# A change to a kernel

A Trainium2 kernel in raw Bass. Each change is traced through the code before it is run; then its result is given, and at the end why.

## The inputs

From the reference program:

~~~python
D_MODEL = 1024
BATCH = 1
SEQ = 512
DEPTH = 2
GRID_W = 64
CTX_LEN = 256
N_EVEN = (DEPTH + 1) // 2
N_ODD = DEPTH // 2
RNN_WIDTH = D_MODEL // 2
LRU_HEADS = 8
LRU_HEAD_DIM = RNN_WIDTH // LRU_HEADS
LRU_CONV = 4
LRU_C = 8.0
LRU_A_MIN = 0.9
LRU_A_MAX = 0.999
HYENA_WIDTH = D_MODEL // 2
HYENA_ORDER = 2
HYENA_SHORT_CONV = 3
FILTER_EMB = 33
FILTER_HIDDEN = 64
HYENA_DECAY_TARGET = 1e-2
HYENA_FAST_PCT = 0.3
HYENA_SLOW_PCT = 1.5
HYENA_SHIFT = 0.05
IN_WIDTH = 2 * RNN_WIDTH + (HYENA_ORDER + 1) * HYENA_WIDTH
CONF_KERNEL = 31
N_EXPERTS = 16
EC_CAPACITY = 2
EXPERT_FF = 1024
N_MOD = 6
EPS = 1e-6
DEPTH_2 = 1
N_MIXERS = 4
MIX_WIDTH = 256
HEAD_DIM = 64
N_HEADS = 4
NORM_EPS = 1e-6
NEG_INF = -1e30
GDN_CONV = 4
GDN_CHUNK = 64
SG_CHUNK = 128
SG_GROUPS = 4
SG_GROUP_DIM = MIX_WIDTH // SG_GROUPS
RWKV_DECAY_RANK = 64
RWKV_A_RANK = 64
RWKV_GN_EPS = 64e-5
RW_WIDTH = 3 * MIX_WIDTH + RWKV_DECAY_RANK + RWKV_A_RANK
NSA_KV_DIM = HEAD_DIM
NSA_CMP_LEN = 32
NSA_SEL_BLOCK = 64
def setup_inputs(seed=0):
    out = dict(first_inputs(seed))
    for name, value in second_inputs(seed + 1).items():
        if name != "x":
            out[name + "_2"] = value
    return out
def setup_inputs(seed=0):
    import zlib
    import numpy as np
    out = dict(_drawn_inputs(seed))
    spreads = {}
    factors = {'conv_a_b': 2.772,
     'lru_br': 51.932,
     'lru_bi': 27.395,
     'conv_b_b': 6.671,
     'filt_freq': 2.904,
     'cf_b1': 8.0,
     'cf_dw_b': 7.293,
     'cf_ln_b': 8.0,
     'cf_b2': 8.0,
     'sg_ln_gain_2': 4.685,
     'sg_ln_bias_2': 32.819,
     'sg_b_s_2': 3.004,
     'rw_w_up_2': 3.293,
     'rw_a0_2': 5.545,
     'rw_k_k_2': 136.26,
     'rw_k_a_2': 3.283,
     'rw_gn_bias_2': 8.0,
     'nsa_cmp_pos_2': 4.99,
     'gdn_norm_2': 2.736,
     'rw_gn_gain_2': 2.978}
    for name, (base, spread) in spreads.items():
        noise = np.random.default_rng([zlib.crc32(name.encode()), seed]).standard_normal(out[name].shape)
        drawn = base * np.exp(spread * noise) if base else spread * noise
        out[name] = jnp.asarray(drawn.astype(out[name].dtype))
    for name, factor in factors.items():
        out[name] = (out[name] * factor).astype(out[name].dtype)
    return out
~~~

## The kernel

This version passes the check below. Parts that the changes do not touch are left out, as marked.

~~~python
import itertools
import math
import numpy as np
import concourse.bass as bass
from concourse import mybir
F32 = mybir.dt.float32
ALU = mybir.AluOpType
ACT = mybir.ActivationFunctionType
AXX = mybir.AxisListType.X
P = 128
T = 512
D = 1024
KD = D // P
# ... lines 14 to 26 left out
GRID_W = 64
# ... lines 28 to 39 left out
VEC = [("norm1_g", 16), ("norm2_g", 16), ("b_mod", 96), ("conv_a_w", 16), ("conv_a_b", 4),
# ... lines 41 to 53 left out
CONST = [("ident", 128), ("ones", 128), ("sign", 128), ("signs", 1), ("blk1", 128), ("i64", 64), ("strict", 64), ("incl", 64),
# ... lines 55 to 63 left out
def shape_constants():
# ... lines 65 to 70 left out
    put("ones", np.ones((P, P)))
# ... lines 72 to 104 left out
def head_constants():
    p, j = np.arange(P)[:, None], np.arange(32)[None, :]
    sums = [(j // 8 == i) * (j % 8 // 4 == p // 64) for i in range(4)]
    rows = [p % 32 == 8 * i + 4 * (np.arange(P)[None, :] // 64) for i in range(4)]
    return np.concatenate(sums + rows + [p // 32 == np.arange(4)[None, :]], 1).astype(np.float32)
# ... lines 110 to 135 left out
class Kernel:
    def __init__(self, nc, a, known):
        self.nc, self.a, self.known, self.counted = nc, a, known, {}
        self.sems, self.count = {}, {}
        sb = lambda name, shape: nc.alloc_sbuf_tensor(name, shape, F32)
# ... lines 141 to 147 left out
        self.MOD = sb("mods", [P, 2, 48, 2])
        self.SM = sb("small", [P, 64])
        self.mrow = sb("mod_rows", [P, 512])
        self.RT = self.mrow[:, :].rearrange("p (i t) -> p i t", t=P)
        self.RS = [self.R, self.SQ[:, 0, :]]
        self.GA = sb("gains", [P, 5, 8])
        self.cs = sb("cond", [P, KD, 32])
        self.LW = sb("lru_state", [P, 2, 4])
        self.SPL = sb("lru_rate", [P, 3, 8])
        self.bank = [nc.alloc_psum_tensor(f"bank{i}", [P, 512], F32) for i in range(8)]
        self.base = -(-nc.sbuf_base // 32) * 32
    def sem(self, name):
        if name not in self.sems:
            self.sems[name] = self.nc.alloc_semaphore(name)
            self.count[name] = 0
        return self.sems[name]
    def up(self, sem, name=None, step=1):
        s = self.sem(sem)
        self.count[sem] += step
        if name is not None:
            assert name not in self.counted, name
            self.counted[name] = (sem, self.count[sem])
        return s, step
    def at(self, name):
        sem, value = self.known[name] if self.known else ("vector", 1)
        return self.sem(sem), value
    def vec(self, ins, name=None):
        ins.then_inc(*self.up("vector", name))
        self.nc.vector.wait_ge(self.sems["vector"], self.count["vector"])
# ... lines 177 to 182 stand in the diff
        return self.nc.tensor.transpose(out, in_, self.con("ident", 0, n, 0, n))
    def here(self, name, engine):
        self.sem(engine)
        self.counted[f"{name}.{engine}"] = (engine, self.count[engine])
    def vector_of(self, name, i=0, n=1, parts=P):
        o = VOFF[name] + i
        return self.V[0:parts, o:o + n]
    def con(self, name, i=0, n=None, p0=0, p1=P):
        o = COFF[name] + i
        return self.C[p0:p1, o:o + (n if n is not None else dict(CONST)[name] - i)]
    def blocks(self, name, i):
        return self.a[name][i].rearrange("p (k c) -> p k c", c=P)
class Place:
    def __init__(self, nc, at):
        self.nc, self.next = nc, at
    def sb(self, name, shape):
        t = self.nc.alloc_sbuf_tensor_at(name, shape, F32, offset=self.next)
        self.next += -(-4 * math.prod(shape[1:]) // 32) * 32
        assert self.next <= self.nc.sbuf_usable_end, name
        return t
    def then(self):
        return Place(self.nc, self.next)
# ... lines 205 to 222 left out
def most_of(filler):
    for n in itertools.count():
# ... lines 225 to 227 left out
def strips_tensor(k, name, c, kd, src, b):
    t = k.nc.tensor
    t.wait_ge(*k.at(f"{name}.sq{c}"))
    for g in range(4):
        ins = k.mm(k.bank[b][32 * g:32 * g + 32, 0:P], k.con("ones", 0, 32), src[:, g * P:(g + 1) * P], c == 0, c == kd - 1)
    ins.then_inc(*k.up("tensor", f"{name}.sum{c}"))
def square_scalar(k, name, c, dst, src, ready, scale=1.0):
    k.nc.scalar.wait_ge(*k.at(ready))
    k.act(k.nc.scalar.activation(dst, src, ACT.Square, scale=scale), f"{name}.sq{c}")
def root_table_scalar(k):
    k.act(k.nc.scalar.activation(k.SM[:, 63:64], k.con("ones", 0, 1), ACT.Sqrt))
# ... lines 239 to 245 left out
def apart_vector(k, name, i=0, rows=None, strip="strip"):
    rows = k.RT[:, i, :] if rows is None else rows
    k.vec(k.nc.vector.tensor_tensor(fm3(k.RS[i][:, :], 4), rows.unsqueeze(1).broadcast_to([P, 4, P]),
                                    k.con(strip).unsqueeze(2).broadcast_to([P, 4, P]), ALU.mult), f"{name}.strips")
# ... lines 250 to 253 left out
def spread_tensor(k, name, b, i=0):
    t = k.nc.tensor
    t.wait_ge(*k.at(f"{name}.strips"))
    k.mm(k.bank[b][:, :], k.con("ones"), k.RS[i][:, :]).then_inc(*k.up("tensor", f"{name}.spread"))
# ... lines 258 to 261 left out
        k.vec(v.scalar_tensor_tensor(out=dst(c), in0=src(c), scalar=k.GA[:, slot, c:c + 1], in1=k.bank[b][:, :],
                                     op0=ALU.mult, op1=ALU.mult), f"{name}.scaled{c}")
def rms_tensor(k, name, kd, n, b=7):
    for c in range(kd):
        k.nc.tensor.wait_ge(*k.at(f"{name}.sq{c}"))
        k.mm(k.bank[b][:, 0:n], k.con("ones"), k.SQ[:, c % 2, 0:n], c == 0, c == kd - 1).then_inc(
            *k.up("tensor", f"{name}.sum{c}"))
        yield
def all_steps(stream):
    for _ in stream:
        pass
def modulate_scalar(k, name, shift, dst):
    for c in range(KD):
        k.nc.scalar.wait_ge(*k.at(f"{name}.scaled{c}"))
        k.act(k.nc.scalar.activation(dst(c), dst(c), ACT.Identity, bias=shift(c)), f"{name}.shifted{c}")
def gain_vector(k, slot, norm, off, layer, scale_chunk, r=0):
    v = k.nc.vector
    k.vec(v.tensor_scalar(k.GA[:, slot, :], k.MOD[:, layer, scale_chunk:scale_chunk + 8, r], 1.0, None, ALU.add))
    k.vec(v.tensor_tensor(k.GA[:, slot, :], k.GA[:, slot, :], k.vector_of(norm, off, 8), ALU.mult))
def project_sync(k, name, sources, free=(None, None)):
    all_steps(project_steps(k, name, sources, free))
# ... lines 283 to 380 left out
    def add(x, y, e, done=None):
# ... lines 382 to 407 left out
def dwconv_vector(k, dst, src, n, wname, w0, stride, ntap, lead, bname=None, b0=0, name=None):
    v, last = k.nc.vector, [j for j in range(ntap) if j != lead][-1]
    bias = None if bname is None else k.vector_of(bname, b0)
    if bias is None:
        k.vec(v.tensor_scalar(dst[:, 0:n], src[:, 0:n], k.vector_of(wname, w0 + lead * stride), None, ALU.mult))
    else:
        k.vec(v.tensor_scalar(dst[:, 0:n], src[:, 0:n], k.vector_of(wname, w0 + lead * stride), bias, ALU.mult, ALU.add))
    for j in range(ntap):
        d = j - lead
        if d:
            lo, hi = max(0, -d), min(n, n - d)
            k.vec(v.scalar_tensor_tensor(out=dst[:, lo:hi], in0=src[:, lo + d:hi + d], scalar=k.vector_of(wname, w0 + j * stride),
                                         in1=dst[:, lo:hi], op0=ALU.mult, op1=ALU.add), name if j == last else None)
# ... lines 421 to 434 left out
        k.vec(v.scalar_tensor_tensor(out=tmp3, in0=tmp3, scalar=1.0 / d, in1=tmp2, op0=ALU.add, op1=ALU.mult))
    k.vec(v.scalar_tensor_tensor(out=tmp, in0=tmp3, scalar=1.0, in1=tmp, op0=ALU.add, op1=ALU.mult))
    k.vec(v.tensor_scalar(x, x, 0.0, None, ALU.max))
    k.vec(v.scalar_tensor_tensor(out=x, in0=tmp, scalar=2.0, in1=x, op0=ALU.mult, op1=ALU.add), f"{name}.softplus")
def softplus_scalar(k, name, x, tmp):
# ... lines 440 to 442 left out
    k.act(s.activation(tmp, tmp, ACT.Exp, scale=-1.0), f"{name}.exp")
ROWS = [(layer, n) for layer in range(2) for n in range(24)]
NEARLY = 4 * KD
def adaln_sync(k, wm, lo, hi, free=()):
    p, slots = k.nc.sync, wm.shape[1]
    for n in range(lo, hi):
        layer, j = ROWS[n]
        if n - slots >= lo:
            p.wait_ge(*k.at(f"ad.row{n - slots}"))
        elif n - lo < len(free):
            p.wait_ge(*k.at(free[n - lo]))
        src = k.a["w_mod"][layer].rearrange("(k p) c -> k p c", p=P)[j % KD][:, (j // KD) * 2048:(j // KD + 1) * 2048]
        p.dma_start(wm[:, (n - lo) % slots, :], src).then_inc(*k.up(f"wm{lo}_{(n - lo) % slots}", f"ad.w{n}", 16))
        yield
def adaln_tensor(k, wm, cs, lo, hi, rows):
    t, slots = k.nc.tensor, wm.shape[1]
    for n in range(lo, hi):
        g, c = n // KD, n % KD
        t.wait_ge(*k.at(f"ad.w{n}"))
        if c == 0 and g >= 2:
            t.wait_ge(*k.at(f"ad.mods{g - 2}"))
        for q in range(4):
            ins = k.mm(k.bank[4 + g % 2][32 * q:32 * q + 32, :], cs[:, c, :], wm[:, (n - lo) % slots, 512 * q:512 * q + 512],
                       c == 0, c == KD - 1)
        ins.then_inc(*k.up("tensor", f"ad.row{n}"))
        if c == 4 and n > lo + KD:
            turned_tensor(k, g - 1, rows)
        yield
    turned_tensor(k, hi // KD - 1, rows)
    yield
def turned_tensor(k, g, rows):
    k.nc.tensor.wait_ge(*k.at("consts"))
    k.nc.tensor.wait_ge(*k.at(f"ad.rows{g}"))
    for j in range(4):
        ins = k.turn(k.bank[4 + g % 2][:, j * P:(j + 1) * P], rows[:, j * P:(j + 1) * P])
    ins.then_inc(*k.up("tensor", f"ad.turned{g}"))
def adaln_vector(k, lo, hi):
    v = k.nc.vector
    for n in range(lo, hi):
        g, c = n // KD, n % KD
        if c == 6 and n > lo + KD:
            mods_vector(k, g - 1)
        if c == KD - 1:
            rows_vector(k, g, k.mrow)
        yield
    mods_vector(k, hi // KD - 1)
    yield
def rows_vector(k, g, rows):
    k.nc.vector.wait_ge(*k.at(f"ad.row{KD * g + KD - 1}"))
    k.vec(k.nc.vector.tensor_copy(rows[:, :], k.bank[4 + g % 2][:, :]), f"ad.rows{g}")
def mods_vector(k, g):
    v, layer, i = k.nc.vector, g // 3, g % 3
    v.wait_ge(*k.at(f"ad.turned{g}"))
    turned = k.bank[4 + g % 2][:, :].rearrange("p (j q r) -> p q j r", q=4, r=32)
    bias = k.vector_of("b_mod", 48 * layer + 16 * i, 16).rearrange("p (q j) -> p q j", q=4)
# ... lines 498 to 503 stand in the diff
class Filters:
    def __init__(self, at):
        self.wm = at.sb("wmod", [P, 3, 2048])
        self.w3 = at.sb("filt_w3", [P, 4, RW])
# ... lines 508 to 517 left out
class Mixer:
    def __init__(self, k):
        at = Place(k.nc, k.base)
        self.kf = at.sb("spectrum", [P, 2, 9, RW])
        self.gw = at.sb("lru_w", [P, 16, P])
        self.filters = Filters(at.then())
        late = at.then()
        self.fw = late.sb("dft", [P, 2, 2 * T])
        self.inv = late.sb("idft", [P, 8, T // 2])
        self.pr = late.sb("proj", [P, 20, T])
        lru = late.then()
        self.slot = lru.sb("lru_slots", [P, 2, 2, 3, T])
        more = lru.then()
# ... lines 531 to 536 stand in the diff
        k.mixed = lru.next
        top = Place(k.nc, (k.nc.sbuf_usable_end - 4 * (KD * TC + TC)) // 32 * 32)
        self.xc = top.sb("ctx", [P, KD, TC])
        self.rc = top.sb("ctx_rms", [P, TC])
        self.ra = k.SQ[:, :, :].rearrange("p s (c t) -> p (s c) t", c=2)
        self.wm = k.X[:, :, :].rearrange("p (s c) t -> p s (c t)", s=2)
# ... lines 543 to 557 left out
def filter_hidden_tensor(k, f, layer):
    t = k.nc.tensor
    t.wait_ge(*k.at(f"sp.w{layer + 1}"))
    if layer:
# ... lines 562 to 566 left out
def zeros_tensor(k, m, count):
    for _ in range(count):
        k.mm(k.bank[7][:, :], m.gw[:, 0, :], m.gw[:, 4:8, :].rearrange("p a b -> p (a b)"))
def opening_tensor(k, m, f, first, second):
    t = k.nc.tensor
    t.wait_ge(*k.at("lru.clear"))
    zeros_tensor(k, m, 1)
    filter_hidden_tensor(k, f, 0)
    t.wait_ge(*k.at("cond"))
# ... lines 576 to 586 left out
    all_steps(rms_tensor(k, "rc", KD, TC, 7))
    next(first)
    all_steps(taps)
    t.wait_ge(*k.at("sp.row0"))
    for c, _ in enumerate(rms_tensor(k, "rx", KD, T, 6)):
# ... lines 592 to 594 left out
    for j, _ in enumerate(bins_tensor(k, f, 0)):
        if j == 1:
            all_steps(first)
        if j in (3, 5, 7, 8):
            next(second)
    for _ in taps_tensor(k, f, 1):
# ... lines 601 to 603 left out
    t, bank = k.nc.tensor, k.bank
# ... lines 605 to 620 left out
def bins_tensor(k, f, o):
    t, bank = k.nc.tensor, k.bank
    t.wait_ge(*k.at(f"sp.parts{o}.1"))
    for j in range(9):
# ... lines 625 to 627 left out
        if j < 8:
# ... lines 629 to 631 left out
            if j < 2:
                ins = k.mm(b[:, :], k.con("sign", 0, P, 0, 1), f.edge[:, :], False, True)
        else:
            for n in range(2):
                k.mm(b[0:1, :], k.con("signs"), f.parts[:, 0, n, :], n == 0, False)
            ins = k.mm(b[0:1, :], k.con("ones", 0, 1, 0, 1), f.edge[:, :], False, True)
        ins.then_inc(*k.up("tensor", f"sp.bins{o}.{j}"))
        yield
def sine_vector(k, ps, layer, dst, name):
    v, f = k.nc.vector, k.vector_of(f"filt_freq{layer}", parts=FHID)
    k.vec(v.tensor_scalar(dst, ps, k.vector_of(f"filt_b{layer + 1}", parts=FHID), f, ALU.add, ALU.mult))
# ... lines 643 to 646 left out
    k.vec(v.scalar_tensor_tensor(out=dst, in0=q, scalar=-c1, in1=dst, op0=ALU.mult, op1=ALU.add))
    k.vec(v.scalar_tensor_tensor(out=dst, in0=q, scalar=-(2 * math.pi - c1), in1=dst, op0=ALU.mult, op1=ALU.add))
    k.vec(v.tensor_scalar(dst, dst, 3.1415925, -3.1415925, ALU.min, ALU.max), name)
def opening_vector(k, m, f):
    v, bank, SPL = k.nc.vector, k.bank, k.SPL
    k.vec(v.memset(k.cs[:, :, :], 0.0), "cond.clear")
    k.vec(v.memset(f.w3[FHID:P, :, :], 0.0), "sp.clear")
    k.vec(v.memset(m.gw[:, :, :], 0.0), "lru.clear")
    k.vec(v.memset(f.hid[FHID:P, 1, :], 0.0))
    k.vec(v.memset(f.hid[FHID:FHID + 1, 1, :], 1.0), "sp.ones")
    v.wait_ge(*k.at("vecs"))
    k.vec(v.tensor_scalar(SPL[:, 0, :], k.vector_of("lru_lam", 0, 8), -1.0, None, ALU.mult), "rate.in")
# ... lines 659 to 675 left out
    all_steps(taps)
    inverse_vector(k, "rc", TC, m.rc)
    mean_vector(k, "rx", KD, T, k.R, 6)
    rows_vector(k, 0, k.mrow)
# ... lines 680 to 687 left out
    all_steps(taps_vector(k, f, 1))
# ... lines 689 to 700 left out
    v, bank, q, parts = k.nc.vector, k.bank, f.q, f.parts
# ... lines 702 to 719 left out
    k.vec(k.nc.vector.scalar_tensor_tensor(out=dst, in0=src, scalar=k.GA[:, slot, c:c + 1], in1=r, op0=ALU.mult, op1=ALU.mult),
          f"{name}.scaled{c}")
def opening_scalar(k, m, f):
# ... lines 723 to 725 left out
    s.wait_ge(*k.at("cond.clear"))
# ... lines 727 to 782 left out
        ins = k.mm(k.bank[b][:, :], k.W[:, n % 2, c, :], k.H[:, c, :], c == 0, c == KD - 1)
# ... lines 784 to 790 left out
        ins = k.mm(k.bank[6][:, 0:TC], k.W[:, n % 2, c, :], m.xc[:, c, :], c == 0, c == KD - 1)
# ... lines 792 to 797 left out
def unit_tensor(k, m, u):
    t, bank = k.nc.tensor, k.bank
    c, n, x, _, _ = unit_of(m, u)
# ... lines 801 to 806 left out
def unit_scalar(k, m, u):
    s, bank = k.nc.scalar, k.bank
# ... lines 809 to 812 left out
    for d in range(2):
        k.act(s.activation(tmp[:, d, :], bank[2 * d][:, 0:n], ACT.Sigmoid, bias=k.vector_of("lru_br", d * KR + c)))
        k.act(s.activation(q[:, d, 1, :], bank[2 * d + 1][:, 0:n], ACT.Sigmoid, bias=k.vector_of("lru_bi", d * KR + c)),
              f"lu{u}.gates" if d else None)
    for d in range(2):
        j = d * KR + c
        k.act(s.activation(q[:, d, 0, :], tmp[:, d, :], ACT.Tanh, scale=k.SPL[:, 1, j:j + 1]))
        k.act(s.activation(tmp[:, d, :], tmp[:, d, :], ACT.Exp, scale=k.SPL[:, 2, j:j + 1]))
    for d in range(2):
        k.act(s.activation(q[:, d, 2, :], q[:, d, 0, :], ACT.Sqrt, scale=-1.0), f"lu{u}.root{d}")
# ... lines 823 to 827 left out
    k.vec(v.scalar_tensor_tensor(out=s, in0=a, scalar=1.0, in1=s, op0=ALU.add, op1=ALU.mult))
    k.vec(v.scalar_tensor_tensor(out=h, in0=a, scalar=1.0, in1=h, op0=ALU.add, op1=ALU.mult))
# ... lines 830 to 846 left out
def hyena_turn_tensor(k, m, o):
    t, bank = k.nc.tensor, k.bank
# ... lines 849 to 855 left out
    ins.then_inc(*k.up("tensor", f"hy{o}.turned"))
def hyena_turn_scalar(k, m, o):
    k.nc.scalar.wait_ge(*k.at(f"hy{o}.turned"))
# ... lines 859 to 862 left out
    t, bank = k.nc.tensor, k.bank
# ... lines 864 to 874 left out
    v, bank, kf, sd = k.nc.vector, k.bank, m.kf, m.sd
# ... lines 876 to 888 left out
    t, bank = k.nc.tensor, k.bank
# ... lines 890 to 897 left out
def hyena_out_vector(k, m, o, c):
    v, z, b = k.nc.vector, m.pr[:, 8 + c, :], k.bank[c]
    front, back = z[:, 0:T // 2], z[:, T - 1:T // 2 - 1:-1]
    bias = k.vector_of("filt_bias", 4 * o + c)
    v.wait_ge(*k.at(f"hy{o}.back{c}"))
    k.vec(v.scalar_tensor_tensor(out=front, in0=front, scalar=bias, in1=b[:, 0:TC], op0=ALU.mult, op1=ALU.add))
    k.vec(v.scalar_tensor_tensor(out=back, in0=back, scalar=bias, in1=b[:, 0:TC], op0=ALU.mult, op1=ALU.add))
# ... lines 905 to 908 left out
    return k.W[:, i, :, :] if i < 2 else m.we[:, :, :]
def out_sync(k, m, experts):
    p = k.nc.sync
    for i in range(KD):
# ... lines 913 to 918 stand in the diff
                unit_sync(k, experts, n)
        p.wait_ge(*k.at(f"in{18 + i}.mm" if i < 2 else "in19.mm" if i == 2 else f"wo.mm{i - 3}"))
        p.dma_start(out_weights(k, m, i % 3), k.blocks("w_out", i)).then_inc(*k.up(f"wo{i % 3}", f"wo.w{i}", 16))
def out_half_tensor(k, m, i, q):
    for c in range(4 * q, 4 * q + 4):
        ins = k.mm(k.bank[4 + i % 4][:, :], out_weights(k, m, i % 3)[:, c, :], m.pr[:, 4 + c, :], c == 0, c == KD - 1)
    return ins
def out_tensor(k, m, experts):
    t = k.nc.tensor
# ... lines 928 to 933 stand in the diff
        if i >= 3:
            t.wait_ge(*k.at(f"wo.w{i}"))
            if i >= 4:
                t.wait_ge(*k.at(f"wo.out{i - 4}"))
# ... lines 938 to 942 left out
def out_vector(k, m, experts):
    v = k.nc.vector
    router_vector(k, experts)
    v.wait_ge(*k.at("x.again"))
    for i in range(KD):
# ... lines 948 to 955 stand in the diff
    rows = adaln_sync(k, m.filters.wm, KD, 2 * KD, [f"ad.row{n}" for n in (6, 7, 5)])
    for _ in range(3):
        next(rows)
    p.wait_ge(*k.at("lru.clear"))
    p.dma_start(m.gw[0:64, :, 0:64], a["lru_w"][0]).then_inc(*k.up("lru_w0", "lru.w0", 16))
    p.dma_start(m.gw[64:128, :, 64:128], a["lru_w"][1]).then_inc(*k.up("lru_w1", "lru.w1", 16))
    block_sync(k, 0)
    block_sync(k, 1)
    all_steps(rows)
    p.wait_ge(*k.at(f"ad.row{2 * KD - 1}"))
    p.dma_start(m.fw[:, :, :], a["dft"].rearrange("p (k t) -> p k t", k=2)).then_inc(*k.up("dft", "hy.dft", 16))
    p.dma_start(m.inv[:, :, :], a["idft"].rearrange("p (k t) -> p k t", k=8)).then_inc(*k.up("idft", "hy.idft", 16))
    rows = adaln_sync(k, m.wm, 2 * KD, NEARLY)
    p.wait_ge(*k.at(f"mx.scaled{KD - 1}"))
    next(rows)
    next(rows)
# ... lines 972 to 980 stand in the diff
def mixer0_tensor(k, m, experts):
    t = k.nc.tensor
    first = adaln_tensor(k, m.filters.wm, k.cs, 0, KD, k.mrow)
    second = adaln_tensor(k, m.filters.wm, k.cs, KD, 2 * KD, k.mrow)
    opening_tensor(k, m, m.filters, first, second)
# ... lines 986 to 992 stand in the diff
        if n == 1:
            all_steps(bins_tensor(k, m.filters, 1))
        if n:
            unit_tensor(k, m, n - 1)
        else:
            all_steps(second)
    for n in range(KR, 16):
# ... lines 1000 to 1018 stand in the diff
def mixer0_vector(k, m, experts):
# ... lines 1020 to 1026 stand in the diff
                      f"cc.conv{n}")
        v.wait_ge(*k.at(f"in{n}.mm"))
        dwconv_vector(k, m.pr[:, KR + n, :], k.bank[7][:, :], T, "conv_a_w", n, KR, 4, 1, "conv_a_b", n, f"cx.conv{n}")
        if n >= 2:
            for d in range(2):
# ... lines 1032 to 1035 left out
    for n in range(KR, 16):
        v.wait_ge(*k.at(f"in{n}.mm"))
        c = n - KR
        dwconv_vector(k, m.pr[:, 8 + c, :], k.bank[6 + n % 2][:, :], T, "conv_b_w", c, 12, 3, 1, "conv_b_b", c, f"in{n}.out")
        if c < KR:
# ... lines 1041 to 1060 stand in the diff
    v.wait_ge(*k.at("consts.more"))
    fence(k, "layer0", "vector")
def gated_vector(k, m, c):
    k.nc.vector.wait_ge(*k.at(f"in{16 + c}.out"))
# ... lines 1065 to 1084 left out
class Experts:
    def __init__(self, k, layer):
        L, at = f"_{layer}", Place(k.nc, k.base)
        self.layer, self.name = layer, f"e{layer}"
# ... lines 1089 to 1096 left out
        self.pt, self.tok = k.R, k.mrow
# ... lines 1098 to 1107 left out
        self.rg = (at if layer else top).sb("router_gain" + L, [P, KD + 1, 32])
# ... lines 1109 to 1112 left out
        assert layer == 0 or late.next <= k.nc.sbuf_usable_end
# ... lines 1114 to 1117 left out
        up = [(i, q, e, j) for i in range(NPAIR) for e in range(2) for j in range(2) for q in (1, 3)]
# ... lines 1119 to 1125 left out
def router_sync(k, m):
    k.nc.sync.dma_start(m.rt[:, :, :], k.a["router"][m.layer].rearrange("p (k e) -> p k e", k=KD)).then_inc(
        *k.up("router", f"{m.name}.router", 16))
def unit_sync(k, m, n, h=None):
    i, q, e, j = m.order[n]
    src, dst = k.a[f"exp_w{q}"][m.layer].rearrange("e j p (k f) -> e j p k f", k=4)[2 * i + e, j], m.ring[n % NRING]
# ... lines 1132 to 1157 left out
def router_vector(k, m):
    v = k.nc.vector
    gain_vector(k, 2, "norm2_g", 8 * m.layer, m.layer, 32)
# ... lines 1161 to 1163 left out
    shift = k.MOD[:, m.layer, 24:24 + KD, 0].unsqueeze(2).broadcast_to([P, KD, NE])
# ... lines 1165 to 1168 left out
def route_sums_tensor(k, m, c, squares):
# ... lines 1170 to 1177 left out
    if c == 0:
        ins = k.mm(b[:, P:P + NE], k.con("ones"), m.sh[:, :], False, True)
    ins.then_inc(*k.up("tensor", f"{m.name}.n.sum{c}"))
def route_tensor(k, m):
    t, bank, name = k.nc.tensor, k.bank, m.name
# ... lines 1183 to 1187 left out
        ins = k.turn(bank[2][0:NE, n * P:(n + 1) * P], m.pb[:, n, :])
# ... lines 1189 to 1205 left out
def route_scalar(k, m):
    s, bank, name = k.nc.scalar, k.bank, m.name
    s.wait_ge(*k.at(f"{name}.mean"))
    k.act(s.activation(m.rs[:, :], m.rs[:, :], ACT.Sqrt), f"{name}.root")
    k.act(s.activation(k.SM[:, 62:63], k.con("ones", 0, 1), ACT.Exp))
    s.wait_ge(*k.at(f"{name}.centred"))
    k.act(s.activation(m.pb[:, :, :], m.pb[:, :, :], ACT.Exp), f"{name}.exp")
    for n in range(NT):
        for h in range(2):
            s.wait_ge(*k.at(f"{name}.h_tm{n}.{h}"))
            k.act(s.activation(m.ht[:, n, 512 * h:512 * h + 512], bank[4 + (2 * n + h) % 4][:, :], ACT.Identity,
                               scale=m.rs[:, n:n + 1]), f"{name}.ht{n}.{h}")
        s.dma_start(k.a[f"rows{m.layer}"][n * P:(n + 1) * P, :], m.ht[:, n, :]).then_inc(*k.up(f"{name}.rows{n}", f"{name}.kept{n}", 16))
def route_vector(k, m):
    v, bank, name, SM = k.nc.vector, k.bank, m.name, k.SM
# ... lines 1221 to 1264 left out
        ins = k.mm(b[:, 0:NE + 1], picked(m, i)[:, n, :, :].rearrange("p e c -> p (e c)"), m.told[:, n, :], n == 0, n == NT - 1)
# ... lines 1266 to 1281 left out
def rows_pool(k, m):
# ... lines 1283 to 1285 left out
    for i in range(NPAIR - NFETCH, NPAIR):
# ... lines 1287 to 1289 left out
        g.indirect_dma_start(rows_of(m, i), None, k.a[f"rows{m.layer}"], bass.IndirectOffsetOnAxis(m.place[:, 0:1], 0)).then_inc(
# ... lines 1291 to 1304 left out
def gather_scalar(k, m, i, h):
    k.nc.scalar.wait_ge(*k.at(f"{m.name}.gather{i}.{h}"))
    for c in range(4 * h, 4 * h + 4):
        k.act(k.nc.scalar.activation(m.xs[:, c, :], k.bank[6 + h][:, (c % 4) * P:(c % 4 + 1) * P], ACT.Identity,
                                     bias=k.MOD[:, m.layer, 24 + c, 0:1], scale=k.GA[:, 2, c:c + 1]),
# ... lines 1310 to 1333 left out
    t, bank = k.nc.tensor, k.bank
    t.wait_ge(*k.at(f"{m.name}.hs{i}.{e}"))
    for c in range(4):
        ins = k.turn(bank[2 + e][:, c * P:(c + 1) * P], m.hs[:, e, c * P:(c + 1) * P])
# ... lines 1338 to 1355 left out
        k.vec(v.scalar_tensor_tensor(out=k.X[:, c, :], in0=k.bank[4 + c % 2][:, :], scalar=k.MOD[:, m.layer, 40 + c, 0:1],
                                     in1=k.X[:, c, :], op0=ALU.mult, op1=ALU.add), f"{m.name}.add{i}.{c}")
# ... lines 1358 to 1372 left out
    t, bank = k.nc.tensor, k.bank
# ... lines 1374 to 1447 left out
        at = Place(k.nc, k.base)
        self.wm = at.sb("cf_wmod", [P, 14, 2048])
# ... lines 1450 to 1452 left out
        self.rows = at.sb("cf_rows", [P, 512])
        self.fast = Pairs(k, Place(k.nc, k.base + 8 * 8192), "c2", ((0, 1), (6, 7)))
def mixer1_sync(k, m, experts):
    rows, slots = adaln_sync(k, m.wm, NEARLY, len(ROWS)), m.wm.shape[1]
    for i, _ in enumerate(project_steps(k, "c1", [k.blocks("cf_w1", c + KD * q) for c in range(KD) for q in range(2)])):
# ... lines 1458 to 1464 left out
    k.nc.sync.wait_ge(*k.at(f"ad.row{NEARLY + 7}"))
# ... lines 1466 to 1468 left out
    k.nc.sync.wait_ge(*k.at(f"ad.row{len(ROWS) - 1}"))
# ... lines 1470 to 1472 left out
    t, bank = k.nc.tensor, k.bank
    spread_tensor(k, "c0", 2)
    rows = adaln_tensor(k, m.wm, k.cs, NEARLY, len(ROWS), m.rows)
# ... lines 1476 to 1479 left out
    for _ in range(KD):
# ... lines 1481 to 1522 left out
def mixer1_vector(k, m, experts):
    v, bank, u, gs = k.nc.vector, k.bank, m.u, m.gs
# ... lines 1525 to 1527 left out
    rows, half = T // GRID_W, (CF_K - 1) // 2
    tap = lambda d, c: k.vector_of("cf_dw_w", (half + d) * KD + c)
    for i in range(KD):
# ... lines 1531 to 1538 left out
        for d in range(-(rows - 1), rows):
            if d:
                lo, hi = max(0, -d * GRID_W), min(T, T - d * GRID_W)
# ... lines 1542 to 1559 left out
    v.wait_ge(*k.at(f"ad.row{len(ROWS) - 1}"))
# ... lines 1561 to 1570 left out
        at = Place(k.nc, k.base)
# ... lines 1572 to 1587 left out
        self.at, self.til, self.qt, self.aq, self.kh = (d.sb("delta_" + n, [P, 4, T]) for n in ("at", "til", "qt", "aq", "kh"))
        self.bv, self.aak, self.ark, self.vv, self.kv = (d.sb("delta_" + n, [P, 2, T]) for n in ("bv", "aak", "ark", "v", "kv"))
        self.lam = d.sb("delta_lam", [P, 4, NCH])
        self.z3, self.up = self.ys[:, 4, :], self.ys[:, 5, 0:256]
# ... lines 1592 to 1610 left out
        self.wm = self.pj[:, 8:12, :].rearrange("p (s k) t -> p s (k t)", s=2).rearrange("p s (k c) -> p s k c", c=P)
# ... lines 1612 to 1694 left out
        rows = m.pj[:, 2 * i:2 * i + 2, :].rearrange("p e t -> p (e t)")
# ... lines 1696 to 1733 left out
        k.vec(v.scalar_tensor_tensor(out=y, in0=lw, scalar=k.vector_of("rw_mu_2", c), in1=y, op0=ALU.mult, op1=ALU.add),
              f"rw.mixed{c}")
# ... lines 1736 to 1772 left out
        self.rows = k.SQ
# ... lines 1774 to 1798 left out
        ins = k.mm(b[:, :], w[:, c, :], k.H[:, c, :], c == 0, c == KD - 1)
# ... lines 1800 to 1839 left out
def open_scalar(k, g, j):
    s, row = k.nc.scalar, g.rows[:, j % 2, :]
# ... lines 1842 to 1845 left out
    s.dma_start(k.a["gates"][j], row).then_inc(*k.up(f"gate{j % 2}", f"gates.stored{j}", 16))
# ... lines 1847 to 1951 left out
def head_sums_tensor(k, name, after, src, b):
    k.nc.tensor.wait_ge(*k.at(after))
    k.mm(k.bank[b][:, :], k.con("blk1"), src).then_inc(*k.up("tensor", name))
# ... lines 1955 to 1959 left out
        ins = k.mm(k.bank[b][32 * g:32 * g + 32, 0:P], m.heads[:, 32 * i:32 * i + 32], src[:, g * P:(g + 1) * P], i == 0, last)
# ... lines 1961 to 1977 left out
def head_square_scalar(k, name, after, dst, src, scale=1.0):
    k.nc.scalar.wait_ge(*k.at(after))
    k.act(k.nc.scalar.activation(dst, src, ACT.Square, scale=scale), name)
# ... lines 1981 to 1983 left out
    k.vec(v.scalar_tensor_tensor(out=x, in0=k.bank[b][:, :], scalar=-1.0 / HD, in1=x, op0=ALU.mult, op1=ALU.add),
          f"{name}.centred{i}")
# ... lines 1986 to 1988 left out
    k.vec(v.scalar_tensor_tensor(out=x, in0=x, scalar=gain, in1=k.bank[b][:, :], op0=ALU.mult, op1=ALU.mult), f"{name}.scaled{i}")
# ... lines 1990 to 1995 left out
def to_rows_tensor(k, name, b, src, dst=HALVES):
# ... lines 1997 to 1999 left out
    ins.then_inc(*k.up("tensor", f"{name}.turned"))
    yield
def to_rows_scalar(k, name, b, dst):
    yield
    k.nc.scalar.wait_ge(*k.at(f"{name}.turned"))
# ... lines 2005 to 2007 left out
def gdn_prepare_tensor(k, m, filler):
    t, bank, PJ, SL = k.nc.tensor, k.bank, m.pj, m.sl
# ... lines 2010 to 2022 left out
    for p in range(2):
# ... lines 2024 to 2026 left out
        k.mm(bank[1][:, :], k.con("selb", p * P, P, 32, 36), SL[32:36, :]).then_inc(*k.up("tensor", f"gp{p}.spread"))
        yield
        yield
        for _ in range(5 - 2 * p):
# ... lines 2031 to 2058 left out
        for _ in range(5 - 2 * p):
# ... lines 2060 to 2065 left out
    v, bank, PJ, SL, SM = k.nc.vector, k.bank, m.pj, m.sl, k.SM
# ... lines 2067 to 2094 left out
        k.vec(v.scalar_tensor_tensor(out=m.til[:, p, :], in0=key, scalar=-1.0, in1=B, op0=ALU.mult, op1=ALU.mult))
# ... lines 2096 to 2103 left out
        k.vec(v.scalar_tensor_tensor(out=E, in0=E, scalar=-1.0, in1=BB, op0=ALU.mult, op1=ALU.mult))
# ... lines 2105 to 2139 left out
    t, bank, PJ = k.nc.tensor, k.bank, m.pj
# ... lines 2141 to 2174 left out
    s, bank, PJ = k.nc.scalar, k.bank, m.pj
# ... lines 2176 to 2195 left out
        k.act(s.activation(L, L, ACT.Exp, scale=-1.0), f"rp{p}.exp2")
# ... lines 2197 to 2201 left out
def rwkv_prepare_vector(k, m):
# ... lines 2203 to 2207 left out
    for p in range(2):
# ... lines 2209 to 2239 left out
        v.wait_ge(*k.at(f"rp{p}.vv.turned"))
# ... lines 2241 to 2316 left out
def levels_tensor(k, m, d):
    t = k.nc.tensor
    for p in range(4):
# ... lines 2320 to 2326 left out
        ins.then_inc(*k.up("tensor", f"lv0.turned{p}"))
# ... lines 2328 to 2353 left out
def levels_vector(k, m, d):
# ... lines 2355 to 2358 left out
    for p in range(4):
        v.wait_ge(*k.at(f"lv0.turned{p}"))
# ... lines 2361 to 2446 left out
def spatial_tensor(k, m, filler):
# ... lines 2448 to 2461 left out
    for n in range(NT):
# ... lines 2463 to 2466 left out
        ins.then_inc(*k.up("tensor", f"sp.turned{n}"))
# ... lines 2468 to 2501 left out
def spatial_vector(k, m):
# ... lines 2503 to 2511 left out
    for n in range(NT):
        v.wait_ge(*k.at(f"sp.turned{n}"))
# ... lines 2514 to 2521 left out
UNITS = [(n // 2, n % 2, 2 * (n % 3)) for n in range(2 * NT)]
FIRST = ((0, 2), (1, 5))
NBANKS = (1, 2, 5, 6)
def keys_tensor(k, m):
# ... lines 2526 to 2533 left out
    ins.then_inc(*k.up("tensor", "ky.turned"))
# ... lines 2535 to 2563 left out
def keys_vector(k, m):
# ... lines 2565 to 2574 left out
    v.wait_ge(*k.at("ky.turned"))
# ... lines 2576 to 2606 left out
def scores_tensor(k, m, n):
    t, bank = k.nc.tensor, k.bank
    c, hp, _ = UNITS[n]
    n1, n2, _ = blocks_of(m, c)
# ... lines 2611 to 2618 left out
    for e, r in enumerate(HALVES):
        _, b, o = score_banks(k, n, e)
# ... lines 2621 to 2624 left out
def turned_weights_tensor(k, m, n):
# ... lines 2626 to 2630 left out
    for e in range(2):
        for j, (o, w, _) in enumerate(blocks_of(m, c)[2]):
            ins = k.turn(bank[4 + 2 * e + j // 4][0:w, (j % 4) * P:(j % 4 + 1) * P], m.sc[:, u + e, o:o + w])
        ins.then_inc(*k.up("tensor", f"at{n}.turned{e}"))
# ... lines 2635 to 2726 left out
def turned_weights_scalar(k, m, n):
# ... lines 2728 to 2730 left out
    for e in range(2):
        bb, pt = (k.bank[4 + 2 * e], k.bank[5 + 2 * e]), m.pt[:, e, :]
        s.wait_ge(*k.at(f"at{n}.turned{e}"))
# ... lines 2734 to 2750 left out
def merge_sync(k, m):
# ... lines 2752 to 2754 left out
    for c in range(KD):
        if c >= 2:
            p.wait_ge(*k.at(f"mg.y{c - 2}.3"))
        p.dma_start(m.wm[:, c % 2, :, :], k.blocks("w_branch", c)).then_inc(*k.up(f"merge_w{c % 2}", f"mg.w{c}", 16))
# ... lines 2759 to 2775 left out
def merge_vector(k, m):
    v = k.nc.vector
    for c in range(KD):
        row, sg = m.mix[:, c, :], m.sg[:, c % 2, :, :]
# ... lines 2780 to 2788 left out
def second_sync(k, m):
# ... lines 2790 to 2796 left out
    all_steps(pairs_sync(k, m.fast, "w3", [k.blocks("w_out_2", i) for i in range(KD)], (last, last)))
# ... lines 2798 to 2862 left out
def two_weights_vector(k, e):
    v, g = k.nc.vector, k.SM[:, 16:24]
    k.vec(v.tensor_tensor(k.GA[:, 3, :], k.vector_of("final_g", 0, 8), k.vector_of("norm_gain_2", 0, 8), ALU.mult))
    k.vec(v.tensor_tensor(g, k.vector_of("final_g", 0, 8), k.vector_of("final_g", 0, 8), ALU.mult))
# ... lines 2867 to 2878 left out
def two_norms_vector(k):
    v, bank, r = k.nc.vector, k.bank, k.RT[:, 0, :]
    v.wait_ge(*k.at(f"n1.sum{KD - 1}"))
    k.vec(v.tensor_scalar(r, bank[3][:, 0:P], 1.0 / D, k.con("eps16"), ALU.mult, ALU.add), "n1.mean")
# ... lines 2883 to 2890 left out
def small_vector(k, m):
# ... lines 2892 to 2895 left out
    for c in range(KD):
        k.vec(v.scalar_tensor_tensor(out=k.X[:, c, :], in0=k.X[:, c, :], scalar=k.vector_of("final_g", c), in1=bank[4][:, :],
                                     op0=ALU.mult, op1=ALU.mult))
def second_vector(k, m):
# ... lines 2900 to 2910 left out
    for _ in range(4 * EARLY):
# ... lines 2912 to 2926 left out
    for c in range(KD):
        k.vec(v.scalar_tensor_tensor(out=k.X[:, c, :], in0=k.X[:, c, :], scalar=k.vector_of("final_gain_2", c), in1=bank[2][:, :],
                                     op0=ALU.mult, op1=ALU.mult), f"n3.out{c}")
def build(nc, a, known):
    k = Kernel(nc, a, known)
    nc.sync.dma_start(k.V[:, :], a["vecs"]).then_inc(*k.up("vecs", "vecs", 16))
    mixer0, experts0, mixer1, experts1, second = Mixer(k), Experts(k, 0), Conformer(k), Experts(k, 1), Second(k)
    mixer0_vector(k, mixer0, experts0)
# ... lines 2935 to 2938 left out
    mixer0_scalar(k, mixer0)
# ... lines 2940 to 2943 left out
    mixer0_tensor(k, mixer0, experts0)
# ... lines 2945 to 2947 left out
    experts_tensor(k, experts0, first_sums)
    mixer1_tensor(k, mixer1, experts1)
    def both_sums(c):
        for i in (c - 2,) if 2 <= c < KD - 1 else (KD - 3, KD - 2, KD - 1) if c == KD - 1 else ():
# ... lines 2952 to 2957 stand in the diff
    mixer0_sync(k, mixer0, experts0)
    fence(k, "layer0", "sync")
    experts_sync(k, experts0, NEARLIER)
    fence(k, experts0.name, "sync")
# ... lines 2962 to 3027 left out
def program(make, shapes):
    known, nc = {}, None
    for _ in range(2):
# ... lines 3031 to 3033 left out
        for layer in range(2):
            a[f"rows{layer}"] = nc.dram_tensor(f"token_rows{layer}", (T, D), F32, kind="Internal").ap()
# ... lines 3036 to 3048 left out
~~~

## The check

Each version is built for the chip and then run in the instruction-level simulator with its race detector on. The run must end, and the outputs must be finite and agree with the reference within bounds. A version can fail by a data race, a semaphore race, a deadlock, NaN or inf, wrong values, a read of memory that it has not written, or a refusal by the build. The simulator fills memory that was never written with NaN and refuses most reads of bytes that still belong to an earlier tile. The race detector takes semaphore waits and drains, with what follows from them, as order. Queue order serves between TensorE's matmuls and transposes, except in the row-tile case below; on another engine it does not order a compute instruction's write after an earlier compute instruction's read, whatever the distance. It also counts as data races, when nothing orders them, two engines on one PSUM bank and 32-partition quadrant, reads included; two matmuls from different row tiles of one tiling mode into one bank and quadrant; and two Pool instructions in which different Q7 cores both read or both write the same 16 partitions, the cores being counted from each operand's start partition. A wait on an engine's compute instruction covers its earlier compute instructions. Most reads of SBUF or PSUM bytes last written under another tensor's name are refused, padding included.

## Change 1, to the kernel above

~~~diff
--- before.py
+++ after.py
@@ -177,6 +177,9 @@
     def act(self, ins, name=None):
         ins.then_inc(*self.up("scalar", name))
         self.nc.scalar.wait_ge(self.sems["scalar"], self.count["scalar"])
+    def pool(self, ins, name=None):
+        ins.then_inc(*self.up("pool", name))
+        self.nc.gpsimd.wait_ge(self.sems["pool"], self.count["pool"])
     def mm(self, out, lhsT, rhs, start=True, stop=True):
         return self.nc.tensor.matmul(out, lhsT, rhs, start=start, stop=stop, skip_group_check=True)
     def turn(self, out, in_, n=P):
@@ -498,6 +501,35 @@
     for r in range(2):
         o = k.MOD[:, layer, 16 * i:16 * i + 16, r].rearrange("p (q j) -> p q j", q=4)
         k.vec(v.tensor_tensor(o, turned[:, :, :, r], bias, ALU.add), f"ad.mods{g}" if r else None)
+def summed_pool(k, m, lo, hi):
+    p = k.nc.gpsimd
+    for n in range(lo, hi):
+        g, c = n // KD, n % KD
+        w, scale = m.wm[:, (n - lo) % 2, :], k.cs[:, c, 0:1]
+        p.wait_ge(*k.at(f"ad.w{n}"))
+        if c == 0:
+            p.wait_ge(*k.at(f"ad.sums{g - 1}" if n > lo else "cond"))
+            k.pool(p.tensor_scalar(m.acc[:, :], w, scale, None, ALU.mult), f"ad.row{n}")
+        else:
+            k.pool(p.tensor_scalar(w, w, scale, None, ALU.mult))
+            k.pool(p.tensor_tensor(m.acc[:, :], m.acc[:, :], w, ALU.add), f"ad.row{n}")
+def sums_tensor(k, m, g):
+    t = k.nc.tensor
+    t.wait_ge(*k.at(f"ad.row{KD * g + KD - 1}"))
+    t.wait_ge(*k.at(f"ad.mods{g - 2}"))
+    for q in range(4):
+        ins = k.mm(k.bank[4 + g % 2][32 * q:32 * q + 32, :], k.con("ones", 0, 32), m.acc[:, 512 * q:512 * q + 512])
+    ins.then_inc(*k.up("tensor", f"ad.sums{g}"))
+def sums_vector(k, g, rows):
+    k.nc.vector.wait_ge(*k.at(f"ad.sums{g}"))
+    k.vec(k.nc.vector.tensor_copy(rows[:, :], k.bank[4 + g % 2][:, :]), f"ad.rows{g}")
+def gain_mods_vector(k, g):
+    v, layer, i = k.nc.vector, g // 3, g % 3
+    v.wait_ge(*k.at(f"ad.turned{g}"))
+    turned = k.bank[4 + g % 2][:, :].rearrange("p (j q r) -> p q j r", q=4, r=32)
+    bias = k.vector_of("b_mod", 48 * layer + 16 * i, 16).rearrange("p (q j) -> p q j", q=4)
+    o = k.MOD[:, layer, 16 * i:16 * i + 16, 0].rearrange("p (q j) -> p q j", q=4)
+    k.vec(v.tensor_tensor(o, turned[:, :, :, 0], bias, ALU.add), f"ad.mods{g}")
 def steps_of(n):
     for _ in range(n):
         yield
@@ -531,6 +563,7 @@
         self.tmp = lru.sb("lru_tmp", [P, 2, 2, T])
         self.we = lru.sb("w_more", [P, KD, P])
         hy = late.then()
+        self.acc = lru.then().sb("mod_sums", [P, 2048])
         self.sd = hy.sb("z_spectrum", [P, 2, NT, RW])
         self.zt = hy.sb("z_tm", [P, 4, RW])
         self.xz = [self.pr[:, 0:KR, :].rearrange("p c (q t) -> p c q t", q=2), more.sb("z_halves", [P, KR, 2, T // 2])]
@@ -913,6 +946,7 @@
         if i == 3:
             p.wait_ge(*k.at("cc3.mm"))
             router_sync(k, experts)
+            p.wait_ge(*k.at(f"ad.sums{NEARLY // KD - 1}"))
             unit_sync(k, experts, 0)
             p.wait_ge(*k.at(f"hy1.product{NT - 1}"))
             for n in range(1, NEARLIER):
@@ -928,6 +962,7 @@
     for i in range(3):
         t.wait_ge(*k.at(f"wo.w{i}"))
         t.wait_ge(*k.at("ya3"))
+        t.wait_ge(*k.at("ad.mods3"))
         out_half_tensor(k, m, i, 0)
     t.wait_ge(*k.at(f"hy1.out{KR - 1}"))
     for i in range(KD):
@@ -948,8 +983,7 @@
         v.wait_ge(*k.at(f"wo.mm{i}"))
         k.vec(v.scalar_tensor_tensor(out=k.X[:, i, :], in0=k.bank[4 + i % 4][:, :], scalar=k.MOD[:, 0, 16 + i, 0:1],
                                      in1=k.X[:, i, :], op0=ALU.mult, op1=ALU.add), f"wo.out{i}")
-ROWS_BEHIND = (5, 7, 9, 11, 13, 14, 15)
-ROWS_WITH = {7: 1, 9: 1, 11: 1, 13: 1, 15: 1, 16: 1, 17: 2, 18: 1}
+ROWS_WITH = (*range(2, 10), *range(12, 18))
 def mixer0_sync(k, m, experts):
     p, a = k.nc.sync, k.a
     all_steps(adaln_sync(k, m.filters.wm, 0, KD))
@@ -972,9 +1006,8 @@
     p.dma_start(k.C[:, NFIRST:], a["consts"][:, NFIRST:]).then_inc(*k.up("consts_more", "consts.more", 16))
     for n in range(2, 20):
         block_sync(k, n)
-        for _ in range(ROWS_WITH.get(n, 0)):
+        if n in ROWS_WITH:
             next(rows)
-    all_steps(rows)
     p.wait_ge(*k.at(f"ad.row{NEARLY - 1}"))
     p.dma_start(k.X[:, :, :], a["x_fm"].rearrange("p (k t) -> p k t", k=KD)).then_inc(*k.up("x_in", "x.again", 16))
     out_sync(k, m, experts)
@@ -986,7 +1019,6 @@
     t.wait_ge(*k.at(f"mx.shifted{KD - 1}"))
     t.wait_ge(*k.at("lru.w0"))
     t.wait_ge(*k.at("lru.w1"))
-    rows = adaln_tensor(k, m.wm, k.cs, 2 * KD, NEARLY, k.mrow)
     for n in range(KR):
         ctx_block_tensor(k, m, n)
         block_tensor(k, n, 7, f"cx.conv{n - 1}" if n else "sp.row1")
@@ -1000,19 +1032,20 @@
         block_tensor(k, n, 6 + n % 2, f"in{n - 2}.out" if n >= 6 else "cc.conv3" if n == 4 else "cx.conv3")
         if n in UNIT_AFTER:
             unit_tensor(k, m, UNIT_AFTER[n])
-        if n in ROWS_BEHIND:
-            next(rows)
+        if n == 10:
+            sums_tensor(k, m, 2)
+        if n == 12:
+            turned_tensor(k, 2, k.mrow)
     for o in range(2):
         hyena_turn_tensor(k, m, o)
-        next(rows, None)
         block_tensor(k, 16 + 2 * o, 6, f"in{14 + 2 * o}.out")
-        next(rows, None)
+        if o:
+            sums_tensor(k, m, 3)
         hyena_bins_tensor(k, m, o)
-        next(rows, None)
         block_tensor(k, 17 + 2 * o, 7, f"in{15 + 2 * o}.out")
-        next(rows, None)
+        if o:
+            turned_tensor(k, 3, k.mrow)
         hyena_back_tensor(k, m, o)
-        next(rows, None)
     out_tensor(k, m, experts)
     t.wait_ge(*k.at("consts.more"))
     fence(k, "layer0", "tensor")
@@ -1020,7 +1053,6 @@
     v = k.nc.vector
     opening_vector(k, m, m.filters)
     rows_vector(k, 1, k.mrow)
-    rows = adaln_vector(k, 2 * KD, NEARLY)
     for n in range(KR):
         v.wait_ge(*k.at(f"cc{n}.mm"))
         dwconv_vector(k, m.ra[:, n, :], k.bank[6][:, 0:TC], TC, "conv_a_w", n, KR, 4, 1, "conv_a_b", n,
@@ -1041,20 +1073,19 @@
             folded_vector(k, m, 0, c)
         for u, d in chains.get(n, ()):
             unit_vector(k, m, u, d)
-        if n in ROWS_BEHIND:
-            next(rows)
-    next(rows)
-    next(rows)
+        if n == 11:
+            sums_vector(k, 2, k.mrow)
+        if n == 13:
+            gain_mods_vector(k, 2)
     hyena_products_vector(k, m, 0)
-    next(rows)
-    next(rows)
     for c in range(KR):
         hyena_out_vector(k, m, 0, c)
         folded_vector(k, m, 1, c)
     hyena_products_vector(k, m, 1)
-    all_steps(rows)
+    sums_vector(k, 3, k.mrow)
     for c in range(KR):
         gated_vector(k, m, c)
+    gain_mods_vector(k, 3)
     for c in range(KR):
         hyena_out_vector(k, m, 1, c)
     out_vector(k, m, experts)
@@ -2952,6 +2983,7 @@
             two_sums_tensor(k, experts1, i)
     experts_tensor(k, experts1, both_sums)
     second_tensor(k, second)
+    summed_pool(k, mixer0, 2 * KD, NEARLY)
     for m in (experts0, experts1):
         rows_pool(k, m)
     p, out = nc.sync, a["out"].rearrange("p (k t) -> p k t", k=KD)
~~~

### Trace

1. The hunks in order.
- `pool`: a Pool helper that increments and waits on semaphore "pool".
- `summed_pool`, `sums_tensor`, `sums_vector`, `gain_mods_vector`: touch `m.wm` (a view of `k.X`), `k.cs`, `m.acc`, banks 4 and 5, `k.mrow`, and `k.MOD` r=0.
- `Mixer`: `acc` [P, 2048], 8 KiB, after `we`.
- `out_sync`: a wait on `ad.sums3` before unit 0.
- `out_tensor`: a wait on `ad.mods3`.
- `ROWS_WITH` becomes a tuple; `all_steps(rows)` goes.
- Tensor and vector: the `rows` generators go; sums and turns stand at n = 10 to 13 and in o = 1.
- `build`: `summed_pool` precedes `rows_pool`.

2. Are all rows still loaded? `adaln_sync` covers n = 16..31. Two `next(rows)` issue 16 and 17. The tuple holds 8 + 6 = 14 values, so blocks 2..9 bring rows 18..25 and blocks 12..17 bring 26..31. The `yield` follows `dma_start`, so the sixteenth `next` has issued row 31. None is lost.

3. Slot reuse of `wm`. Row 18 waits for `ad.row16`, the single Pool multiply into `acc`. Row 19 waits for `ad.row17`, the add that follows the in-place multiply. Each Pool instruction is followed by its own wait, and a wait on the add covers the multiply. Row 26 waits for `ad.row24`. The reload of X waits for `ad.row31`. DMA writes are therefore ordered after both Pool accesses. `(n - lo) % 2` agrees with the sync side, where `slots` = 2. The first DMA into X still follows `mx.scaled7`.

4. Pool operands. Both instructions are fp32 in SBUF, [128, 2048], the multiply with a [P,1] scalar `k.cs[:, c, 0:1]`; no PSUM is named. All operands start at partition 0, so core k touches only its own 16 partitions. `cs` is ready through "cond", waited at n = 16 and lasting afterwards. The Trainium skill's GPSIMD page requires a semaphore wait only where another core's partitions are read, and the helper waits anyway.

5. Can Pool overwrite `acc` while TensorE reads it? At n = 24, c = 0, Pool waits for `ad.sums2`, carried by the fourth matmul. TensorE matmuls complete in program order, so all four reads are over. In the other direction, `sums_tensor` waits for `ad.row23`, then `ad.row31`. Every byte of `acc` is written at c = 0 before an add reads it. That closes.

6. Values. Formerly out[r, col] was the sum over c and p of cs[p,c,r]·w. Now acc[p, col] sums over c for r = 0, and `ones` [128, 32] sums over p, giving equal rows in each 32-row strip. Four strips at 32q fill all 128 partitions of the bank, as before. After the turn, `r=32` index 0 holds the wanted value. For g = 2: layer 0, chunks 32..47; for g = 3: layer 1, chunks 0..15. Bias slices use the same formula as `mods_vector`.

7. Does anyone read r = 1 of those chunks? That slot now stays unwritten and would be NaN. The printed readers of chunks 24, 32 and 40 use r = 0, and `gain_vector` defaults to r = 0. Context normalisation belongs to layer 0's first chunks, group 0, which is untouched. No printed line reads the missing values; some readers are left out.

8. Bank 4. `sums_tensor(2)` at n = 10 waits for `ad.mods0`, the last adaln read of bank 4. The old code held bank 4 from n = 5 (row 16) until `turned2` in o = 1, so that stretch has no other user. `sums_vector(2)` at n = 11 waits for sums2. `turned_tensor(2)` after block 12 waits for `ad.rows2`, and mods at n = 13 wait for `ad.turned2`.

9. Bank 5. The old group 3 accumulated there from after block 16 to after `hyena_bins` and block 19, and was still held across the second `hyena_back_tensor`, because `turned3` came after it. The new sums3, rows3, turned3 and mods3 lie in that stretch except the read in mods3, now after `gated_vector`. Could `out_half_tensor` i = 1 write bank 5 (4 + 1) during that read, since `ya3` no longer covers it? The new `t.wait_ge(*k.at("ad.mods3"))` stands before the first half, i = 0. That closes it.

10. `mrow`. The write at n = 11 follows sums2, which is behind `turned1` (`all_steps(second)` at n = 0) on TensorE. The write for group 3 follows sums3, behind `turned2`. Later experts' use through `tok` follows mods3 on vector, hence turned3.

11. Deadlock at group 2? Row 26 sits after `block_sync(12)` and needs `ad.row24`, which needs sums2, after tensor block 10. Blocks up to 12 are already issued by sync. Rows 24 and 25 need only rows 22 and 23, which need no sums. The vector at n = 11 has given `in11.out` before waiting for sums2; tensor block 12 needs `in10.out`. No cycle.

12. Deadlock at group 3? Row 31 needs `ad.row29` and is issued before `block_sync(18)`. Tensor does block 18, sums3, bins 1, block 19, then waits for `ad.rows3`. Vector does products 1 (fed by bins 1), then `sums_vector(3)`, gated units (blocks 16..19), mods3 (turned3), then `hyena_out`, fed by back 1. Each wait points at something already issued. `out_tensor` waits for mods3 only after back 1, and mods3 does not need `out`.

13. `ad.mods1` has its producer in lines left out; the removed `adaln_vector(2*KD, NEARLY)` produced only mods2 (n = 30) and mods3, so it was not lost.

14. Where does `acc` lie? It starts at `lru.next`, just past `we`, and `k.mixed` keeps its value. `z_halves` starts after `slot` and takes 8 KiB, exactly the length of `tmp`; the bytes of `acc` are not in it. Does an expert tensor land there early? The unit 0 DMA now waits for sums3, and by i = 3 the wait on `in19.mm` already covers sums3, which also covers the router's DMA. Whether the filters or the top-placed `ctx` reach these 8 KiB depends on sizes not printed. The total cannot be formed.

15. The "pool" counter rises in queue order, and Pool waits after each increment. Names `ad.row16..31` and `ad.rows2/3` have one producer each, since the old generators are gone.

16. Every printed path is ordered. The riskiest access is the late bank 5 read by `gain_mods_vector(k, 3)`, closed by the `ad.mods3` wait in `out_tensor`. The remaining doubt is the placement of `acc` beside `ctx` and the filters. The forecast is a pass.

Verdict before the run: it passes the check (chance of passing: 77 in 100).

### Result

The version passed the check. It also gave the right result on a Trainium2 chip.

## Why change 1 passed

A near version deadlocked:

~~~text
DeadlockException: Deadlock detected!
simulate(): machine quiescent with 9 timeline(s) still parked — deadlock:
  Core 0: SP waits for PL, PL waits for PE, PE waits for SP.
  Core 0: SP is stuck at I-14589 (DMACopy, kernel.py:458): pool (Sem161) is 15 and must be >= 16. PL I-14438 (TensorScalarPtr, kernel.py:512) would add 1, but PL is stuck at it; 14 more instructions would add to it.
  Core 0: PL is stuck at I-14438 (TensorScalarPtr, kernel.py:512): tensor (Sem102) is 83 and must be >= 85. PE I-6938 (Matmult, kernel.py:184) would add 1, but comes 8 instructions after I-6930, where PE is stuck; 869 more instructions would add to it.
[cut]
~~~

From that version to this one:

~~~diff
--- before.py
+++ after.py
@@ -984,5 +984,5 @@
         k.vec(v.scalar_tensor_tensor(out=k.X[:, i, :], in0=k.bank[4 + i % 4][:, :], scalar=k.MOD[:, 0, 16 + i, 0:1],
                                      in1=k.X[:, i, :], op0=ALU.mult, op1=ALU.add), f"wo.out{i}")
-ROWS_WITH = range(4, 18)
+ROWS_WITH = (*range(2, 10), *range(12, 18))
 def mixer0_sync(k, m, experts):
     p, a = k.nc.sync, k.a
@@ -1033,10 +1033,10 @@
         if n in UNIT_AFTER:
             unit_tensor(k, m, UNIT_AFTER[n])
-        if n == 13:
+        if n == 10:
             sums_tensor(k, m, 2)
+        if n == 12:
+            turned_tensor(k, 2, k.mrow)
     for o in range(2):
         hyena_turn_tensor(k, m, o)
-        if o == 0:
-            turned_tensor(k, 2, k.mrow)
         block_tensor(k, 16 + 2 * o, 6, f"in{14 + 2 * o}.out")
         if o:
@@ -1074,7 +1074,8 @@
         for u, d in chains.get(n, ()):
             unit_vector(k, m, u, d)
-        if n == 14:
+        if n == 11:
             sums_vector(k, 2, k.mrow)
-    gain_mods_vector(k, 2)
+        if n == 13:
+            gain_mods_vector(k, 2)
     hyena_products_vector(k, m, 0)
     for c in range(KR):
~~~

The easiest place to break is the loop around group 2. In the sync loop, `block_sync(k, 12)` is followed by row 26, whose slot needs `ad.row24`. Pool gives that only after `ad.sums2`, because at n = 24 it waits on `ad.sums{g - 1}` before it overwrites `m.acc`. TensorE must therefore reach `sums_tensor(k, m, 2)` without any block weights queued behind row 26. `if n == 10:` ensures this: blocks up to 12 and row 23 (block 7) are already issued.

The near version called it at `if n == 13:`. Its `range(4, 18)` also placed row 26 after block 12, so block 13's weights stood behind it on SP. The message fits. Row 16 adds 1 to `pool` and rows 17 to 23 add 2 each, which gives 15; SP needs 16, which is `ad.row24`. PL is stuck at its `TensorScalarPtr` for `tensor` 85, likely `ad.sums2`, with 83 reached. PE is stuck at I-6930, likely block 13's weight wait. The new tuple leaves row 26 after block 12 and only issues rows 18 to 25 two blocks earlier, so moving the sums cuts the cycle; that edit alone was not run.

The rule comes from the code: DMA issue on SP is in program order, and a wait there holds back every later load.

The trace in hindsight. The forecast was right, and step 11 decided it: "Row 26 sits after `block_sync(12)`", while sums2 comes after tensor block 10. The recounts hold: 2 + 14 rows, and `z_halves` and `tmp` both 8192 bytes per partition. Steps 7 and 14 left doubts on left-out lines: other readers of r = 1, and the placement of `acc` beside `ctx` and the filters. Step 8 inferred bank 4's freedom from the old hold, and step 13 took the producer of `ad.mods1` to be in left-out lines. The simulator pass shows no detected fault from these on that run, and the chip run gave right values."}

To carry over. When a slot's release is made to depend on another engine's partial result, find the first load that needs that release and check that the consumer giving it needs no load queued behind it on the same issuing engine.
